# A change to a kernel

A Trainium2 kernel in raw Bass. Each change is traced through the code before it is run; then its result is given, and at the end why.

## The inputs

From the reference program:

~~~python
D_MODEL = 1024
BATCH = 1
SEQ = 256
DEPTH = 2
D_MIX = D_MODEL
HG_HEADS = 4
HG_WIDTH = D_MIX // 4
HG_HEAD_DIM = HG_WIDTH // HG_HEADS
HG_KEY_DIM = 64
HG_CHUNK = 16
LRU_WIDTH = D_MIX // 4
LRU_BLOCKS = 4
LRU_BLOCK_DIM = LRU_WIDTH // LRU_BLOCKS
CONV_WIDTH = 4
LRU_C = 8.0
DA_WIDTH = D_MIX - HG_WIDTH - LRU_WIDTH
DA_HEADS = 4
DA_HEAD_DIM = DA_WIDTH // (2 * DA_HEADS)
Q_BLOCK = 128
D_FF = 3584
N_EXPERTS = 8
TOP_K = 2
N_DENSE = (DEPTH + 1) // 2
N_MOE = DEPTH // 2
DN_ALPHA = (2.0 * DEPTH) ** 0.25
DN_BETA = (8.0 * DEPTH) ** -0.25
EPS = 1e-5
PROJ_SIZES = (HG_HEADS * HG_KEY_DIM, HG_HEADS * HG_KEY_DIM, HG_WIDTH, HG_WIDTH,
              LRU_WIDTH, LRU_WIDTH, DA_WIDTH, DA_WIDTH, DA_WIDTH)
PROJ_SPLITS = tuple(sum(PROJ_SIZES[:i + 1]) for i in range(len(PROJ_SIZES) - 1))
D_PROJ = sum(PROJ_SIZES)
kernel_name = 'hybrid_hgrn2_rglru_diffattn_moe_deepnorm'
~~~

The reference program's inputs, by name, type and shape:

~~~text
x: float32 [1, 256, 1024]
w_in: float32 [2, 1024, 3072]
w_out: float32 [2, 1024, 1024]
hg_lb_logits: float32 [2, 256]
hg_norm_g: float32 [2, 256]
lru_conv_w: float32 [2, 4, 256]
lru_conv_b: float32 [2, 256]
lru_wa: float32 [2, 4, 64, 64]
lru_ba: float32 [2, 256]
lru_wx: float32 [2, 4, 64, 64]
lru_bx: float32 [2, 256]
lru_lambda: float32 [2, 256]
da_lq1: float32 [2, 64]
da_lk1: float32 [2, 64]
da_lq2: float32 [2, 64]
da_lk2: float32 [2, 64]
da_norm_g: float32 [2, 512]
ln1_g: float32 [2, 1024]
ln1_b: float32 [2, 1024]
ln2_g: float32 [2, 1024]
ln2_b: float32 [2, 1024]
ffn_wg: float32 [1, 1024, 3584]
ffn_wu: float32 [1, 1024, 3584]
ffn_wd: float32 [1, 3584, 1024]
router_w: float32 [1, 1024, 8]
moe_wg: float32 [1, 8, 1024, 3584]
moe_wu: float32 [1, 8, 1024, 3584]
moe_wd: float32 [1, 8, 3584, 1024]
~~~

## The kernel

This version passes the check below. Parts that the changes do not touch are left out, as marked.

~~~python
import math
from contextlib import ExitStack
import concourse.bass as bass
from concourse import mybir
P = 128
SLOT_RAW = 3
SLOT_SPLIT = 3
AHEAD = 3
PIECE = 2048
FAR = -3.0e38
def decoder_trunk(nc, x, w_in, w_out, hg_lb_logits, hg_norm_g, lru_conv_w, lru_conv_b, lru_wa, lru_ba,
                  lru_wx, lru_bx, lru_lambda, da_lq1, da_lk1, da_lq2, da_lk2, da_norm_g,
                  ln1_g, ln1_b, ln2_g, ln2_b, ffn_wg, ffn_wu, ffn_wd, router_w, moe_wg, moe_wu, moe_wd, out):
# ... lines 14 to 16 left out
    _, SEQ, D = x.shape
    DEPTH = w_in.shape[0]
    TB = SEQ // P
    DC = D // P
    NCOL = w_in.shape[2] // 256
    F = ffn_wg.shape[2]
    FB = F // 512
# ... lines 24 to 33 left out
    assert (SEQ, D, DEPTH, NCOL, FB * 512, E) == (256, 1024, 2, 12, 3584, 8)
# ... lines 35 to 38 left out
    N_MIX = NCOL + len(OUT_ORDER)
    N_FFN = 6 * FB
    MIX0 = [l * (N_MIX + N_FFN) for l in range(DEPTH)]
    DENSE0 = MIX0[0] + N_MIX
    MOE0 = MIX0[1] + N_MIX
    NB = FB // 2 + 1
    ITEM0 = MOE0 + 12
    SEAM0 = ITEM0 + N_FFN - 14
    RING, ONCE, FIRST = 14, 7, 2
    assert N_FFN % RING == 0 and N_FFN % SLOT_SPLIT == 0
    TURN = N_FFN // FB
    assert TURN % SLOT_RAW == 0 and TURN % SLOT_SPLIT == 0
    C_LB, C_HGN, C_CW, C_CB, C_BA, C_BX, C_LAM, C_DAN, N_VEC = 0, 4, 8, 24, 28, 32, 36, 40, 48
    ctx = ExitStack()
    with ctx:
        def sb(name, shape, dt=f32, where=ctx):
            return where.enter_context(nc.sbuf_tensor(name, shape, dt))
# ... lines 56 to 62 stand in the diff
        mixT_hi = sb("mixT_hi", [P, DC * SEQ], f32r)
        with ExitStack() as places:
            once_t = [sb(f"once{k}", [P, PIECE], f32, places) for k in range(SLOT_SPLIT + 2)]
        w_hi = [sb(f"w_hi{k}", [P, PIECE], f32r) for k in range(SLOT_SPLIT)]
        mixT_lo = sb("mixT_lo", [P, DC * SEQ], f32r)
        actT_lo = sb("actT_lo", [P, DC * SEQ], f32r)
        raw = ring_t[0:SLOT_RAW]
        norm_gb = sb("norm_gb", [P, 2, D])
        xres = sb("xres", [P, TB, D])
        ident = sb("ident", [P, P])
        ident_alpha = sb("ident_alpha", [P, P])
        iota_row = sb("iota_row", [P, P])
        before = sb("before", [P, P], bf16)
# ... lines 76 to 85 left out
        with ExitStack() as places:
            gate_a = sb("gate_a", [P, DEPTH, 2, P], f32, places)
            gate_x = sb("gate_x", [P, DEPTH, 2, P], f32, places)
# ... lines 89 to 105 left out
        with ExitStack() as mixer_only:
# ... lines 107 to 138 left out
            dv = [run[n][:, :].rearrange("p (t n) -> p t n", t=TB) for n in (2, 1)]
            prob1 = shared[:, :, :].rearrange("p a n -> p (a n)").rearrange(
                "p (m h k) -> p m h k", m=2, h=DA_HEADS)
            prob0 = sides_t[:, :, :].rearrange("p m (h k) -> p m h k", h=DA_HEADS)
            hsq, hout = rel
# ... lines 144 to 150 stand in the diff
        once_more.append(sb("once_more1", [P, PIECE]))
        hid_sig = sb("hid_sig", [P, 1024])
        hid1 = sb("hid1", [P, 512])
        picked_next = sb("picked_next", [P, SEQ + 1])
        logit = sb("logit", [P, TB, E])
# ... lines 156 to 181 left out
        with ExitStack() as places:
            first_t = [sb(f"first{k}", [P, PIECE], f32, places) for k in range(FIRST)]
        with ExitStack() as places:
            sb("w_hi_above", [P, PIECE], f32, places)
            mix_hi = w_hi + [sb("w_hi3", [P, PIECE], f32r, places)]
        xg_tok = sb("xg_tok", [P, D])
        hid = sb("hid0", [P, 1024])
        keep += [sb(f"keep{n}", [P, 2 * SEQ], bf16) for n in (1, 2)]
        vec_rows = sb("vec_rows", [N_VEC, P])
        sb("first_end", [P, PIECE - 5 * P])
        hid2 = [hid[:, 0:512], hid1[:, :]]
# ... lines 193 to 201 left out
        sel_tmp = sel_area[:, 4 * COLS * E:8 * COLS * E].rearrange("p (k t c e) -> p k t c e", k=2, t=TB, c=COLS)
        above = sel_area[:, 8 * COLS * E:8 * COLS * E + E * E].rearrange("p (a b) -> p a b", a=E)
        def last_bank(t, h):
            return bank[3 if t + h == 0 else 4 + 2 * t + h]
        bank = [ctx.enter_context(nc.psum_tensor(f"bank{k}", [P, 512], f32)) for k in range(8)]
# ... lines 207 to 212 stand in the diff
        x_in = [sem(f"x_in{t}") for t in range(TB)]
        vec_in, gate_in, lam_in, norm_in, rw_in, stored = [
            sem(n) for n in "vec_in gate_in lam_in norm_in rw_in stored".split()]
        consts, consts2, lam_taken, vecT_done, vec_done, lam_exp, lam_done, lamB_done, lx_blank = [
            sem(n) for n in "consts consts2 lam_taken vecT_done vec_done lam_exp lam_done lamB_done lx_blank".split()]
        sums_done, x_ready, xT_done, xT_hi_ready, xT_lo_ready, norm_used = [
            sem(n) for n in "sums_done x_ready xT_done xT_hi_ready xT_lo_ready norm_used".split()]
        taken, f_ready, logf_done, qk_ready, rel_done, exp_done, side_done, level_done, level_taken = [
            sem(n) for n in ("taken f_ready logf_done qk_ready rel_done exp_done side_done "
                             "level_done level_taken").split()]
        xc_ready, gates_done, act_lru, tanh_done, root_in, root_done, gelu_in, gelu_sig, lru_out, lru_hi = [
            sem(n) for n in ("xc_ready gates_done act_lru tanh_done root_in root_done gelu_in gelu_sig "
                             "lru_out lru_hi").split()]
        score_done, score_taken, max_done, prob_done, ratio_done, w_done, wT_done, wT_taken = [
            sem(n) for n in "score_done score_taken max_done prob_done ratio_done w_done wT_done wT_taken".split()]
        hpv_done, hsq_done, hms_done, hstd_done, hgate_done, hout_done, hT_done, hT_hi_ready, mix_lo = [
            sem(n) for n in "hpv_done hsq_done hms_done hstd_done hgate_done hout_done hT_done hT_hi_ready mix_lo".split()]
        dpv_done, dsq_done, dms_done, dstd_done, dout_done, dT_done, dT_hi_ready = [
            sem(n) for n in "dpv_done dsq_done dms_done dstd_done dout_done dT_done dT_hi_ready".split()]
        soft_ready, decay_done, var_done, ln_std = [sem(n) for n in "soft_ready decay_done var_done ln_std".split()]
        d_silu, d_h, d_hi, d_lo = [sem(n) for n in "d_silu d_h d_hi d_lo".split()]
        x_whole, x_whole_end, logit_done, gap_done, gap_exp, m_gate = [
            sem(n) for n in "x_whole x_whole_end logit_done gap_done gap_exp m_gate".split()]
        routed_done, rank_done, items_done, xs_done, xs_free = [
            sem(n) for n in "routed_done rank_done items_done xs_done xs_free".split()]
        m_pick, m_pickT, m_pick_out, m_slot, m_gath, m_xg_tok, m_xgT, m_xg_hi, m_xg_lo, m_back, m_acc = [
            sem(n) for n in ("m_pick m_pickT m_pick_out m_slot m_gath m_xg_tok m_xgT m_xg_hi m_xg_lo "
                             "m_back m_acc").split()]
        m_silu, m_h, m_T, m_T_hi, m_T_lo, m_y_full, m_y_half = [
            sem(n) for n in "m_silu m_h m_T m_T_hi m_T_lo m_y_full m_y_half".split()]
        dve_step, act_step, pool_step = sem("dve_step"), sem("act_step"), sem("pool_step")
        def ring(c, turns=0):
            return c % SLOT_RAW, c % SLOT_SPLIT, 16 * (c // SLOT_RAW + 1) + 16 * (TURN // SLOT_RAW) * turns, c + TURN * turns
        actT = [t[:, :].rearrange("p (c t) -> p c t", c=DC) for t in (actT_hi, actT_lo)]
        xg_hi, xg_lo = actT_lo[:, 0:DC * P], actT_lo[:, DC * P:2 * DC * P]
# ... lines 248 to 261 stand in the diff
            k = c - MOE0 - FIRST - RING
            return k if isinstance(i, int) and i == 0 and 0 <= k < ONCE else None
        def first_of(c, i):
            return c - MOE0 if isinstance(i, int) and i == 0 and c - MOE0 < FIRST else None
        def early(c, i):
# ... lines 267 to 276 stand in the diff
            return SEAM0 + p if p < 8 else SEAM0 + p + 2 if p < 12 else SEAM0 + p - 32 if p >= 40 else ITEM0 + p - 12
        def lin(p):
            return at(p) - N_FFN if p < 12 else at(p)
        mixT = [t[:, :].rearrange("p (c t) -> p c t", c=DC) for t in (mixT_hi, mixT_lo)]
        x_whole_t = ring_t[SLOT_RAW + AHEAD + SLOT_SPLIT][:, :].rearrange("p (c t) -> p c t", c=DC)
# ... lines 282 to 284 left out
            return actT[k][:, 4 * (q % 2):4 * (q % 2) + 4, q // 2 * P:(q // 2 + 1) * P]
        def round_heads(r):
            return (1, (2 * r, 2 * r + 1)) if r < 2 else (0, tuple(range(DA_HEADS)))
        in_v = w_in.rearrange("l (c p) (b n) -> l b p c n", p=P, n=256)
        out_v = w_out.rearrange("l (q c p) n -> l q p c n", p=P, c=2)
# ... lines 290 to 302 stand in the diff
            def load(c, src, turns=0, reuse=True):
                slot, _, _, n = ring(c, turns)
                if reuse:
                    sp.wait_ge(lo_ready, n - SLOT_RAW + 1)
                dst = raw[slot][:, :].rearrange("p (c n) -> p c n", c=src.shape[1])
                sp.dma_start(dst, src).then_inc(full[slot], 16)
            def load_router():
                sp.dma_start(rw[:, :, :], router_w[0].rearrange("(c p) e -> p c e", p=P)).then_inc(rw_in, 16)
            def load_mixer(l):
                for j in range(NCOL):
                    if l == 0 and j == 0:
                        for t in range(TB):
                            sp.dma_start(xres[:, t, :], x[0, t * P:(t + 1) * P, :]).then_inc(x_in[t], 16)
                        for h in range(2):
                            dst = raw[0][:, h * 1024:(h + 1) * 1024].rearrange("p (c n) -> p c n", c=4)
                            sp.dma_start(dst, in_v[0, ORDER[0], :, 4 * h:4 * h + 4, :]).then_inc(full[0] if h else first_in, 16)
                        for k, v in enumerate((da_lq1, da_lk1, da_lq2, da_lk2)):
                            sp.dma_start(lam_rows[:, k, :], v.rearrange("(a l) d -> a (l d)", a=1)).then_inc(lam_in, 16)
                        continue
                    load(MIX0[l] + j, in_v[l, ORDER[j]], reuse=MIX0[l] + j >= SLOT_RAW)
                    if l and j in FIRST_AT:
                        load_first(FIRST_AT[j])
                for j, q in enumerate(OUT_ORDER):
                    load(MIX0[l] + NCOL + j, out_v[l, q])
# ... lines 327 to 333 stand in the diff
                    sp.wait_ge(used, c - RING - ONCE + 1)
                elif k >= RING:
                    where, landed = once_w[once_of(c, i)], got_once[once_of(c, i)]
                    if k == RING:
                        sp.wait_ge(used, MIX0[1] + NCOL)
                    elif k == RING + SLOT_SPLIT + 2:
                        sp.wait_ge(mix_lo, 4 * DEPTH)
                    elif k == RING + SLOT_SPLIT + 3:
                        sp.wait_ge(dpv_done, DEPTH)
                    else:
                        sp.wait_ge(used, MOE0 + min(k - RING - 3, 0))
                elif k < 0:
                    where, landed = first_t[first_of(c, i)][:, :], got_first[first_of(c, i)]
# ... lines 347 to 365 stand in the diff
                        load_piece(c + q, i, moe_up_v[m][e, :, 2 * q:2 * q + 2, 1024 * b:1024 * b + 1024], first=first)
                else:
# ... lines 368 to 375 stand in the diff
                elif k < ITEM0 + 4 - MOE0:
                    load_up(ITEM0, 1, 0, 1, 0, True, (k % 4,))
                elif k < ITEM0 + 8 - MOE0:
                    load_down(ITEM0 + 4, 0, 0, 0, True, (k % 4,))
                else:
# ... lines 381 to 385 left out
            def load_rest(e, i, last, first=False):
                load_up(ITEM0 + 8, 0, e, 2, i, first, (3,) if first else range(4))
                load_up(ITEM0 + 12, 1, e, 2, i, first)
                load_down(ITEM0 + 16, e, 1, i, first)
                load_up(ITEM0 + 20, 0, e, 3, i, first)
                load_up(ITEM0 + 22, 1, e, 3, i, first)
                load_down(ITEM0 + 24, e, 2, i, first)
# ... lines 393 to 401 left out
            with sp.Fori(0, FB) as fb:
                for h in range(2):
                    for m in range(2):
                        load(DENSE0 + 2 * h + m, up_v[m][2 * fb + h], fb)
                for h in range(2):
# ... lines 407 to 413 stand in the diff
            n_first = sp.value_load(item_i[0:1, 0:1], min_val=1, max_val=1 + OVER)
            def expert(col):
                return sp.value_load(item_i[0:1, bass.ds(col + 1, 1)], min_val=0, max_val=E - 1)
            def next_item(col, next_col, i, last=False):
                e = expert(col)
# ... lines 419 to 421 left out
            with sp.Fori(0, n_first) as i:
# ... lines 423 to 429 left out
            for q in range(2 * TB):
                sp.wait_ge(x_ready, 2 * TB * (2 * DEPTH - 1) + q + 1)
                cols = slice(q % 2 * 512, (q % 2 + 1) * 512)
                sp.dma_start(out[0, q // 2 * P:(q // 2 + 1) * P, cols], xres[:, q // 2, cols]).then_inc(stored, 16)
            sp.wait_ge(stored, 16 * 2 * TB)
        @block.gpsimd
        def _(pool):
# ... lines 437 to 445 left out
            step(pool.memset(ident[:, :], 0.0))
            pool.affine_select(out=ident[:, :], in_=ident[:, :], pattern=[[-1, P]], compare_op=ALU.not_equal,
                               fill=1.0, base=0, channel_multiplier=1).then_inc(consts, 1)
            def load_gates():
                for g, t in ((lru_wa, gate_a), (lru_wx, gate_x)):
                    step(pool.memset(t[:, :, :, :], 0.0))
                    view = g.rearrange("l (c h) i j -> h i (l c) j", h=2)
                    for h in range(2):
                        rows = slice(64 * h, 64 * h + 64)
# ... lines 455 to 461 left out
            for n in range(2 * DEPTH):
# ... lines 463 to 469 left out
                step(pool.tensor_scalar(ident_alpha[:, :], ident[:, :], ALPHA, None, ALU.mult))
# ... lines 471 to 514 left out
        def _(pe):
            def product(o, a, b, first, last):
                pe.matmul(o, a[0], b[0], start=first, stop=False, skip_group_check=True)
                pe.matmul(o, a[1], b[0], start=False, stop=False, skip_group_check=True)
                return pe.matmul(o, a[0], b[1], start=False, stop=last, skip_group_check=True)
            def piece(c, width, turns=0):
                _, k, _, n = ring(c, turns)
                pe.wait_ge(lo_ready, n + 1)
                return [t[:, :].rearrange("p (c n) -> p c n", n=width) for t in (w_hi[k], w_lo[k])]
# ... lines 524 to 531 left out
            def add_residual(first, t, h, start=False):
                pe.matmul(bank[first + 2 * t + h][:, :], ident_alpha[:, :], xres[:, t, h * 512:(h + 1) * 512],
                          start=start, stop=False, skip_group_check=True)
            def transpose_x(n):
                for q in range(2 * TB):
# ... lines 537 to 549 left out
                    for c in range(4):
                        last = pe.transpose(bank[q][:, c * P:(c + 1) * P],
                                            xres[:, t, (4 * h + c) * P:(4 * h + c + 1) * P], ident[:, :])
# ... lines 553 to 570 left out
            def route_x():
                def turn(q):
                    pe.wait_ge(x_ready, 2 * TB * (2 * DEPTH - 2) + q + 1)
                    for c in range(4):
                        last = pe.transpose(bank[q][:, c * P:(c + 1) * P],
                                            xres[:, q // 2, (4 * (q % 2) + c) * P:(4 * (q % 2) + c + 1) * P], ident[:, :])
# ... lines 577 to 595 left out
            def first_projection():
                w = [t[:, :].rearrange("p (c n) -> p c n", n=256) for t in (w_hi[0], w_lo[0])]
                for g in range(2):
                    o, s = bank[0][:, g * 256:(g + 1) * 256], slice(g * P, (g + 1) * P)
# ... lines 600 to 611 left out
                    for c in range(DC):
                        if g == 0 and c % 4 == 0:
                            pe.wait_ge(lo_ready if c else first_lo, 1)
                        last = pe.matmul(o, w[1][:, c, s], actT[0][:, c, :], start=False, stop=c == DC - 1,
                                         skip_group_check=True)
                last.then_inc(used, 1)
            def second_projection():
                pe.wait_ge(hi_ready, 2)
                w = [t[:, :].rearrange("p (c n) -> p c n", n=256) for t in (w_hi[1], w_lo[1])]
                for g in range(2):
                    o, s = bank[1][:, g * 256:(g + 1) * 256], slice(g * P, (g + 1) * P)
# ... lines 623 to 626 left out
                    if g == 0:
                        pe.wait_ge(lo_ready, 2)
# ... lines 629 to 631 left out
                last.then_inc(used, 1)
            def project(l, j):
# ... lines 634 to 655 left out
                last.then_inc(used, 1)
            def level(l, m):
# ... lines 658 to 665 left out
                for c in range(2):
                    if m == HG_LEVELS - 1:
                        for h in range(2):
                            r = slice(64 * h, 64 * h + 64)
# ... lines 670 to 672 left out
                    for t in range(TB):
                        q = 2 * t + c
                        s = slice(c * SEQ + t * P, c * SEQ + (t + 1) * P)
                        for h in range(2):
                            r = slice(64 * h, 64 * h + 64)
# ... lines 678 to 693 left out
            def scores(l, r):
# ... lines 695 to 699 left out
                for h in range(2 if r < 2 else DA_HEADS):
                    for m in range(2):
                        rows = slice(64 * m, 64 * m + 64)
# ... lines 703 to 717 left out
            def out_project(l, j, between=None):
# ... lines 719 to 726 left out
                last.then_inc(used, 1)
            def out_project_attention(l):
                for t in range(TB):
                    for h in range(2):
                        for j in (2, 3):
# ... lines 732 to 736 left out
                            if t and h:
                                last.then_inc(used, 1)
# ... lines 739 to 751 left out
            def transpose_weights(k, w):
                for h in range(DA_HEADS):
                    last = pe.transpose(bank[k][:, h * P:(h + 1) * P], w[:, h, :], ident[:, :])
# ... lines 755 to 757 left out
            for l in range(DEPTH):
                transpose_x(2 * l)
                if l == 0:
                    pe.wait_ge(vec_in, 16 * 8)
                    pe.transpose(bank[7][:, 0:N_VEC], vec_rows[:, :], ident[0:N_VEC, 0:N_VEC]).then_inc(vecT_done, 1)
# ... lines 763 to 788 left out
                for c in range(2):
                    for t in range(TB):
                        last = pe.transpose(bank[4][:, c * SEQ + t * P:c * SEQ + (t + 1) * P],
                                            hout[:, :].rearrange("p (t n) -> p t n", t=TB)[:, t, c * P:(c + 1) * P],
                                            ident[:, :])
# ... lines 794 to 810 left out
                for h in range(DA_HEADS):
                    for t in range(TB):
                        last = pe.transpose(bank[4 + h // 2][:, (h % 2) * SEQ + t * P:(h % 2) * SEQ + (t + 1) * P],
                                            dout[:, t, h * P:(h + 1) * P], ident[:, :])
# ... lines 815 to 823 left out
                def gate_up(fb):
                    for k in range(4):
# ... lines 826 to 835 left out
                        last.then_inc(used, 1)
# ... lines 837 to 841 left out
                with pe.Fori(0, FB - 1) as fb:
                    gate_up(fb)
                    for h in range(2):
# ... lines 845 to 849 left out
                        last.then_inc(used, 1)
                gate_up(FB - 1)
                ws = []
                for h in range(2):
                    ws.append(piece(DENSE0 + 4 + h, D, FB - 1))
                    pe.wait_ge(d_lo, 2 * (FB - 1) + h + 1)
# ... lines 856 to 859 left out
                for n in range(2):
                    for h in range(2):
                        last = down_part(ws[h], h, 1, n)
                        if n:
                            last.then_inc(used, 1)
# ... lines 865 to 875 left out
            def split_piece(f, p, width):
                pe.wait_ge(lo_ready, split_count(f, p))
                return [t.rearrange("p (c n) -> p c n", n=width)
                        for t in (hi_of(f, p)[:, :], ring_lo[slot_of(at(p))])]
            def whole_piece(c, width, i):
                k = first_of(c, i)
                if k is not None:
                    pe.wait_ge(got_first[k], 16)
                    return first_t[k][:, :].rearrange("p (c n) -> p c n", n=width)
                k = once_of(c, i)
# ... lines 886 to 892 stand in the diff
                    w = split_piece(f, p + q, 1024 if wide else 512)
                    for k in range(2 if wide else 4):
                        c = 2 * q + k if wide else 4 * q + k
                        for n in range(2 if wide else 1):
                            last = product(bank[m + n][:, :], [a[:, c, :] for a in xg],
                                           [t[:, k, 512 * n:512 * n + 512] for t in w], c == 0, c == DC - 1)
                    last.then_inc(used, 1)
            def up_half(c0, m, i, wide=True):
                width = 512 if wide else 256
                for q in range(4 if wide else 2):
                    w = whole_piece(c0 + q, 2 * width, i)
                    for k in range(2 if wide else 4):
                        c = 2 * q + k if wide else 4 * q + k
                        for r in range(2):
                            last = pe.matmul(bank[m][HALF * r:HALF * r + HALF, 0:width],
                                             xh[:, c % 4, HALF * (c // 4):HALF * (c // 4) + HALF],
                                             w[:, k, width * r:width * r + width], start=c == 0, stop=c == DC - 1,
                                             skip_group_check=True, tile_position=(0, HALF * r))
                    last.then_inc(used, 1)
# ... lines 912 to 923 stand in the diff
                for d in pieces:
                    w = split_piece(f, p + d, D)
                    for k in range(2):
                        for m in range(2):
                            last = product(bank[4 + m][:, :], [t[:, 2 * d + k, :] for t in hT],
                                           [t[:, k, m * 512:(m + 1) * 512] for t in w],
                                           first and d + k == 0, False)
                    last.then_inc(used, 1)
            def down_half(c, n, i, wide=True, first=False, pieces=range(4), hTh=hTh):
                pe.wait_ge(m_T_lo, n)
                for d in pieces if wide else range(2):
                    w = whole_piece(c + d, D, i)
                    r, j = (d // 2, d % 2) if wide else (d, 0)
                    for k in range(2):
                        for m in range(2):
                            last = pe.matmul(bank[4][HALF * m:HALF * m + HALF, :],
                                             hTh[:, 2 * j + k, HALF * r:HALF * r + HALF],
                                             w[:, k, m * 512:(m + 1) * 512],
                                             start=first and d + k == 0, stop=False, skip_group_check=True,
                                             tile_position=(0, HALF * m))
                    last.then_inc(used, 1)
            def take_pick(n):
                pe.wait_ge(m_gate, n)
                for t in range(TB):
                    pe.transpose(bank[3][:, t * P:(t + 1) * P], pick[:, t, :], ident[:, :])
# ... lines 949 to 969 left out
            def transpose_gathered_full(n):
                pe.wait_ge(m_xg_tok, n)
                for c in range(DC):
                    last = pe.transpose(bank[6 + c // 4][:, c % 4 * P:(c % 4 + 1) * P],
                                        xg_tok[:, c * P:(c + 1) * P], ident[:, :])
                last.then_inc(m_xgT, 1)
            def transpose_gathered_half(n, rows=xg_tok):
                pe.wait_ge(m_xg_tok, n)
                for c in range(4):
                    last = pe.transpose(bank[7][:, c * P:(c + 1) * P], rows[:, c * P:(c + 1) * P], ident[:, :])
# ... lines 980 to 986 left out
            def scatter_half(g):
                pe.wait_ge(m_y_half, g + 1)
                for t in range(TB):
                    for h in range(2):
                        rows = slice(HALF * h, HALF * h + HALF)
                        pe.matmul(bank[4 + 2 * t + h][:, :], pickT[rows, t * P:(t + 1) * P],
                                  y_tok[rows, 0:512], start=True, stop=True).then_inc(m_back, 1)
            def full_item(i, f):
                n = NB * i
                pe.wait_ge(m_h, n + 1)
                up_full(f, 12, 2, pieces=(0, 1))
                pe.wait_ge(m_acc, 4 * i + 4)
                turn_full(n + 1)
                up_full(f, 12, 2, pieces=(2, 3))
                down_full(f, 16, n + 1, first=True)
# ... lines 1002 to 1015 left out
            def half_first(i):
                n = NB * i
# ... lines 1018 to 1020 left out
                down_half(ITEM0 + 4, n + 1, i, first=True)
# ... lines 1022 to 1026 left out
            def half_last(i, gather, transpose_gathered):
                n = NB * i
# ... lines 1029 to 1035 left out
            def last_half(i, g):
                n = NB * i
                half_first(i)
                for t in range(TB):
                    for h in range(2):
                        pe.matmul(last_bank(t, h)[:, :], ident[:, :], xres[:, t, h * 512:(h + 1) * 512],
# ... lines 1042 to 1046 left out
                down_half(ITEM0 + 24, n + 3, i, pieces=(0, 1))
                turn_half(n + 4, False)
                down_half(ITEM0 + 24, n + 3, i, pieces=(2,))
                down_half(ITEM0 + 24, n + 3, i, pieces=(3,))
                down_half(SEAM0, n + 4, i, False, hTh=hT_last)
                pe.wait_ge(m_y_half, g + 1)
                for t in range(TB):
                    for h in range(2):
                        rows = slice(HALF * h, HALF * h + HALF)
# ... lines 1056 to 1060 left out
            def seam_full_half(i, f):
                n = NB * i
# ... lines 1063 to 1071 left out
            def seam_half_full(i, g, f_next):
                n = NB * i
# ... lines 1074 to 1084 left out
            def seam_half_half(i, g):
                n = NB * i
# ... lines 1087 to 1099 left out
            up_half(MOE0, 0, 0)
            up_half(MOE0 + 4, 1, 0)
            pe.wait_ge(m_silu, 1)
            up_half(MOE0 + 8, 0, 0)
# ... lines 1104 to 1124 left out
        def _(act):
# ... lines 1126 to 1130 left out
            def hi(c, turns=0):
                slot, k, landed, n = ring(c, turns)
                act.wait_ge(full[slot], landed)
                if c >= SLOT_SPLIT:
                    act.wait_ge(used, n - SLOT_SPLIT + 1)
                act.activation(w_hi[k][:, :], raw[slot][:, :], ACT.Copy).then_inc(hi_ready, 1)
            def first_part(h):
                s = slice(h * 1024, (h + 1) * 1024)
                act.wait_ge(full[0] if h else first_in, 16)
                act.activation(w_hi[0][:, s], raw[0][:, s], ACT.Copy).then_inc(hi_ready if h else first_hi, 1)
# ... lines 1141 to 1147 left out
            def xT_hi(n, parts=range(2 * TB)):
                for q in parts:
# ... lines 1150 to 1172 left out
            def recurrent_gates(l):
                act.wait_ge(gates_done, l + 1)
                for c in range(2):
                    s = slice(c * SEQ, (c + 1) * SEQ)
# ... lines 1177 to 1185 left out
                for c in range(2):
                    s = slice(c * SEQ, (c + 1) * SEQ)
# ... lines 1188 to 1197 left out
            for l in range(DEPTH):
# ... lines 1199 to 1210 left out
                for j in range(NCOL):
# ... lines 1212 to 1214 left out
                    act.wait_ge(used, MIX0[l] + j + 1)
# ... lines 1216 to 1221 left out
                    elif kind == HF:
                        act.activation(logf[:, :], b[:, :], ACT.Sigmoid)
                        done = act.activation(hk[:, :], b[:, :], ACT.Sigmoid, scale=-1.0)
                    elif kind == HI:
                        done = act.activation(hv[:, :, :], b3, ACT.Copy)
                    elif kind == HG:
                        act.activation(hgate, b3, ACT.Copy)
                        done = act.activation(hgate_sig, b3, ACT.Sigmoid)
                    elif kind == LX:
# ... lines 1231 to 1233 left out
                    elif kind == LG:
# ... lines 1235 to 1238 left out
                    elif kind in (DQ, DQ + 1):
                        h = 2 * (kind - DQ)
                        done = act.activation(dq[:, h:h + 2, :], b3, ACT.Copy)
                    elif kind in (DK, DK + 1):
# ... lines 1243 to 1258 left out
                    if j == 8:
                        act.wait_ge(lru_out, l + 1)
                        act.activation(mixT_hi[:, 2 * SEQ:4 * SEQ], lr[:, :], ACT.Copy).then_inc(lru_hi, 1)
# ... lines 1262 to 1275 left out
                for c in range(2):
                    last = act.activation(mixT_hi[:, c * SEQ:(c + 1) * SEQ], bank[4][:, c * SEQ:(c + 1) * SEQ],
# ... lines 1278 to 1290 left out
                for h in range(DA_HEADS):
                    last = act.activation(mixT_hi[:, (4 + h) * SEQ:(5 + h) * SEQ],
# ... lines 1293 to 1309 left out
                def hidden(fb, h):
                    act.wait_ge(used, DENSE0 + 2 * h + 2 + TURN * fb)
                    act.activation(hid_sig[:, 0:512], bank[2 * h][:, :], ACT.Silu).then_inc(d_silu, 1)
                    act.wait_ge(d_h, 2 * fb + h + 1)
                    act.activation(mixT_hi[:, h * 512:(h + 1) * 512], hid2[h], ACT.Copy).then_inc(d_hi, 1)
# ... lines 1315 to 1321 left out
                with act.Fori(0, FB - 1) as fb:
                    blocks(fb)
                    hi(DENSE0 + 7, fb)
                blocks(FB - 1)
                norm_std(1, 0)
                hi(DENSE0 + 7, FB - 1)
# ... lines 1328 to 1330 left out
            act.wait_ge(x_ready, 2 * TB * (2 * DEPTH - 1))
            for t in range(TB):
                act.activation(xs[:, t, :], xres[:, t, :], ACT.Copy).then_inc(xs_done, 1)
            act.wait_ge(gap_done, 1)
            act.activation(gates[:, 0, :], gates[:, 3, :], ACT.Exp).then_inc(gap_exp, 1)
# ... lines 1336 to 1342 stand in the diff
                act.wait_ge(used, done)
                act.wait_ge(m_h, n - 1)
                for k in range(2 if wide else 1):
                    last = act.activation(hid_sig[:, k * 512:(k + 1) * 512], bank[k][:, :], ACT.Silu)
                last.then_inc(m_silu, 1)
            def silu_half(n, done, wide=True, first=False):
                act.wait_ge(used, done)
                if not first:
                    act.wait_ge(m_h, n - 1)
                width = 512 if wide else 256
                act.activation(hid_sig[:, 0:width], bank[0][:, 0:width], ACT.Silu).then_inc(m_silu, 1)
            def turned_full(n, wide=True):
                act.wait_ge(m_T, n)
                for k in range(2 if wide else 1):
# ... lines 1357 to 1377 left out
            def output_full(n, done):
                act.wait_ge(used, done)
# ... lines 1380 to 1383 left out
            def output_half(n, done):
                act.wait_ge(used, done)
                act.wait_ge(m_slot, n)
                act.activation(y_tok[:, 0:512], bank[4][:, :], ACT.Copy, scale=gate_slot[:, :]).then_inc(m_y_half, 1)
            def full_item(i, f):
                n, c = NB * i, N_FFN * i
# ... lines 1390 to 1410 left out
            def half_first(i):
                n, c = NB * i, N_FFN * i
                silu_half(n + 2, SILU_AT[1] + c)
                silu_half(n + 3, SILU_AT[2] + c)
            def half_last(i, rows=None):
                n, c = NB * i, N_FFN * i
# ... lines 1417 to 1426 left out
            def seam_full_half(i, f):
                n, c = NB * i, N_FFN * i
# ... lines 1429 to 1434 left out
            def seam_half_full(i, f_next):
                n, c = NB * i, N_FFN * i
# ... lines 1437 to 1445 left out
            def seam_half_half(i):
                n, c = NB * i, N_FFN * i
# ... lines 1448 to 1453 left out
            silu_half(1, MOE0 + 4, first=True)
# ... lines 1455 to 1476 left out
            act.wait_ge(used, SEAM0 + 2 + N_FFN * i)
# ... lines 1478 to 1482 left out
        def _(dve):
# ... lines 1484 to 1488 left out
            def lo(c, turns=0):
                slot, k, _, n = ring(c, turns)
                dve.wait_ge(hi_ready, n + 1)
                dve.tensor_tensor(w_lo[k][:, :], raw[slot][:, :], w_hi[k][:, :].bitcast(f32),
                                  ALU.subtract).then_inc(lo_ready, 1)
# ... lines 1494 to 1524 left out
            def residual_norm(n, first, count_used):
                def sums(t, h):
                    return bank[first + 2 * t + h]
                for t in range(TB):
                    for h in range(2):
                        if t and h:
                            dve.wait_ge(used, count_used)
# ... lines 1532 to 1555 left out
            def take_level(l, m):
                dve.wait_ge(level_done, HG_LEVELS * l + m + 1)
                w = 1 << max(m - 1, 0)
                for h in range(2):
# ... lines 1560 to 1564 left out
                    if m == 0:
                        mask = ident[:, :].unsqueeze(1).to_broadcast((P, 4, P))
# ... lines 1567 to 1610 left out
            def scale_heads(first, heads, width, o):
                for t in range(TB):
                    s = bank[first + t][:, 0:heads * width].rearrange("p (g w) -> p g w", w=width)
# ... lines 1614 to 1645 left out
            for l in range(DEPTH):
                m0 = MIX0[l]
                if l == 0:
                    xT_lo(0)
                    for h in range(2):
                        part = slice(h * 1024, (h + 1) * 1024)
                        dve.wait_ge(hi_ready if h else first_hi, 1)
                        dve.tensor_tensor(w_lo[0][:, part], raw[0][:, part], w_hi[0][:, part].bitcast(f32),
                                          ALU.subtract).then_inc(lo_ready if h else first_lo, 1)
# ... lines 1655 to 1659 left out
                for c in range(2 if l else 0):
                    s = slice(c * SEQ, (c + 1) * SEQ)
# ... lines 1662 to 1664 left out
                for c in range(2 if l else 0):
                    s = slice(c * SEQ, (c + 1) * SEQ)
# ... lines 1667 to 1677 left out
                for j in range(4):
                    made = []
                    for c in range(2):
                        w = vec[:, C_CW + 8 * l + 2 * j + c:C_CW + 8 * l + 2 * j + c + 1]
                        src = lx[:, c, j:j + SEQ]
                        if j == 0:
                            b = vec[:, C_CB + 2 * l + c:C_CB + 2 * l + c + 1]
                            last = mark(dve.tensor_scalar(xc[:, c, :], src, w, b, ALU.mult, ALU.add))
                        else:
                            dve.wait_ge(dve_step, conv_step[c])
                            last = mark(dve.scalar_tensor_tensor(xc[:, c, :], src, w, xc[:, c, :], ALU.mult, ALU.add))
# ... lines 1689 to 1692 left out
                for m in range(1, HG_LEVELS):
# ... lines 1694 to 1717 left out
                    if m in (5, 6):
                        s = slice((m - 5) * SEQ, (m - 4) * SEQ)
# ... lines 1720 to 1723 left out
                    if m == 7:
                        dve.wait_ge(lru_hi, l + 1)
                        s = slice(2 * SEQ, 4 * SEQ)
                        dve.tensor_tensor(mixT_lo[:, s], lr[:, :], mixT_hi[:, s].bitcast(f32),
# ... lines 1728 to 1752 left out
                for c in range(2):
                    s = slice(c * SEQ, (c + 1) * SEQ)
                    g = vec[:, C_HGN + 2 * l + c:C_HGN + 2 * l + c + 1]
                    last = dve.scalar_tensor_tensor(mixT_lo[:, s], bank[4][:, s], g, mixT_hi[:, s].bitcast(f32),
# ... lines 1757 to 1767 left out
                for h in range(DA_HEADS):
                    if h % 2 == 0:
                        dve.wait_ge(dT_hi_ready, 2 * l + h // 2 + 1)
                    s = slice((4 + h) * SEQ, (5 + h) * SEQ)
                    last = dve.scalar_tensor_tensor(mixT_lo[:, s], bank[4 + h // 2][:, (h % 2) * SEQ:(h % 2 + 1) * SEQ],
                                                    da_g[:, 4 * l + h:4 * l + h + 1], mixT_hi[:, s].bitcast(f32),
# ... lines 1774 to 1783 left out
                def hidden(fb, h):
# ... lines 1785 to 1787 left out
                    s = slice(h * 512, (h + 1) * 512)
                    dve.tensor_tensor(mixT_lo[:, s], hid2[h], mixT_hi[:, s].bitcast(f32),
# ... lines 1790 to 1797 left out
                with dve.Fori(0, FB - 1) as fb:
                    blocks(fb)
                    lo(DENSE0 + 7, fb)
                blocks(FB - 1)
                residual_norm(1, 4, DENSE0 + N_FFN)
                xT_lo(2)
                lo(DENSE0 + 7, FB - 1)
# ... lines 1805 to 1829 left out
            choose_rows(slice(0, 1), iota_half[:, :])
# ... lines 1831 to 1843 left out
            choose_gates(slice(0, 1))
# ... lines 1845 to 1900 left out
            def lo_part(f, p):
                slot = slot_of(at(p))
                dve.wait_ge(hi_ready, split_count(f, p))
                dve.tensor_tensor(ring_lo[slot], ring_w[slot], hi_of(f, p)[:, :].bitcast(f32),
                                  ALU.subtract).then_inc(lo_ready, 1)
            def hidden_full(n, done, wide=True):
                dve.wait_ge(m_silu, n)
                dve.wait_ge(used, done)
                for k in range(2 if wide else 1):
                    s = slice(k * 512, (k + 1) * 512)
                    last = dve.tensor_tensor(hid[:, s], hid_sig[:, s], bank[2 + k][:, :], ALU.mult)
                last.then_inc(m_h, 1)
            def hidden_half(n, done, wide=True):
                dve.wait_ge(m_silu, n)
                dve.wait_ge(used, done)
                width = 512 if wide else 256
                dve.tensor_tensor(hid[:, 0:width], hid_sig[:, 0:width], bank[1][:, 0:width], ALU.mult).then_inc(m_h, 1)
            def turned_full(f, b, wide=True):
                for k in range(2 if wide else 1):
                    s = slice(k * 512, (k + 1) * 512)
# ... lines 1921 to 1923 left out
            def turned_half(n, wide=True, to=2, hTh=hTh):
                dve.wait_ge(m_T, n)
                k = 4 if wide else 2
                dve.tensor_copy(hTh[:, 0:k, :].rearrange("p k r -> p (k r)"), bank[to][:, 0:k * P]).then_inc(m_T_lo, 1)
# ... lines 1928 to 1930 left out
            def gathered_full(f):
                for k in range(2):
                    s = slice(k * 512, (k + 1) * 512)
# ... lines 1934 to 2008 left out
            dve.wait_ge(used, MOE0 + 1)
# ... lines 2010 to 2061 left out
~~~

## The check

Each version is built for the chip and then run in the instruction-level simulator with its race detector on. The run must end, and the outputs must be finite and agree with the reference within bounds. A version can fail by a data race, a semaphore race, a deadlock, NaN or inf, wrong values, a read of memory that it has not written, or a refusal by the build. The simulator fills memory that was never written with NaN and refuses most reads of bytes that still belong to an earlier tile.

## Change 1, to the kernel above

~~~diff
--- before.py
+++ after.py
@@ -56,7 +56,12 @@
         def sem(name):
             return ctx.enter_context(nc.semaphore(name))
         with ExitStack() as places:
-            ring_t = [sb(f"raw{k}", [P, PIECE], f32, places) for k in range(SLOT_RAW + AHEAD + SLOT_SPLIT + 2)]
+            ring_t, pair_t = [], {}
+            for name, n in (("raw0", 2), ("raw2", 1), ("raw3", 1), ("raw4", 2), ("raw6", 2), ("raw8", 1), ("raw9", 1),
+                            ("raw10", 1)):
+                t = sb(name, [P, n * PIECE], f32, places)
+                ring_t += [t[:, k * PIECE:(k + 1) * PIECE] for k in range(n)]
+                pair_t[name] = t[:, :]
         part_t = [sb(f"part{k}", [P, PIECE], f32r) for k in range(SLOT_RAW + AHEAD)]
         w_lo = [sb(f"w_lo{k}", [P, PIECE], f32r) for k in range(SLOT_SPLIT)]
         actT_hi = sb("actT_hi", [P, DC * SEQ], f32r)
@@ -144,7 +149,9 @@
             dsq = shared[:, 0:2, :]
             dout = shared[:, 2:4, :]
         with ExitStack() as places:
-            extra_t = [sb(f"extra{k}", [P, PIECE], f32, places) for k in range(3)]
+            extra_t = [sb("extra0", [P, PIECE], f32, places)]
+            pair_t["extra1"] = sb("extra1", [P, 2 * PIECE], f32, places)[:, :]
+            extra_t += [pair_t["extra1"][:, k * PIECE:(k + 1) * PIECE] for k in range(2)]
         extra_part = [sb(f"extra_part{k}", [P, PIECE], f32r) for k in range(3)]
         once_more = [sb("once_more0", [P, PIECE])]
         gate_slot = sb("gate_slot", [P, 1])
@@ -207,6 +214,7 @@
         full = [sem(f"full{k}") for k in range(SLOT_RAW)]
         first_in, first_hi, first_lo = sem("first_in"), sem("first_hi"), sem("first_lo")
         got = [sem(f"got{k}") for k in range(RING)]
+        got_pair = {k: sem(f"got_pair{k}") for k in (1, 5, 7, 9)}
         got_once = [sem(f"got_once{k}") for k in range(ONCE)]
         got_first = [sem(f"got_first{k}") for k in range(FIRST)]
         hi_ready, lo_ready, used = sem("hi_ready"), sem("lo_ready"), sem("used")
@@ -248,14 +256,13 @@
         hT_hi, hT_lo = mixT_lo[:, 0:8 * P], mixT_lo[:, 8 * P:16 * P]
         xg = [t.rearrange("p (c t) -> p c t", c=DC) for t in (xg_hi, xg_lo)]
         hT = [t.rearrange("p (c t) -> p c t", c=8) for t in (hT_hi, hT_lo)]
-        places = [SLOT_RAW + k for k in range(AHEAD)] + [(MOE0 + k) % SLOT_RAW for k in range(SLOT_RAW)] + [
-            SLOT_RAW + AHEAD + (MOE0 + k) % SLOT_SPLIT for k in range(SLOT_SPLIT)] + [
-            SLOT_RAW + AHEAD + SLOT_SPLIT + 1, SLOT_RAW + AHEAD + SLOT_SPLIT]
-        parts = part_t + w_lo + [actT_hi, mixT_hi]
-        ring_w = [ring_t[k][:, :] for k in places]
+        parts = part_t + w_lo + [actT_hi, mixT_hi] + extra_part
+        tiles = ring_t + extra_t
+        places = [3, 4, 5, 11, 2, 0, 1, 12, 13, 6, 7, 8, 10, 9]
+        assert MOE0 % SLOT_RAW == 2 and MOE0 % SLOT_SPLIT == 2 and len(places) == RING
+        ring_w = [tiles[k][:, :] for k in places]
         ring_lo = [parts[k][:, :] for k in places]
-        ring_w[SLOT_RAW + AHEAD:SLOT_RAW + AHEAD] = [t[:, :] for t in extra_t]
-        ring_lo[SLOT_RAW + AHEAD:SLOT_RAW + AHEAD] = [t[:, :] for t in extra_part]
+        PAIRS = {1: "raw4", 5: "raw0", 7: "extra1", 9: "raw6"}
         once_w = [once_t[SLOT_SPLIT + 1][:, :]] + [once_t[(MOE0 + k) % SLOT_SPLIT][:, :] for k in range(SLOT_SPLIT)] + [
             once_t[SLOT_SPLIT][:, :]] + [t[:, :] for t in once_more]
         def once_of(c, i):
@@ -267,10 +274,25 @@
             return isinstance(i, int) and i == 0 and c - MOE0 - FIRST < RING
         def slot_of(c, i=None):
             return c - MOE0 - FIRST if early(c, i) else (c - MOE0 - FIRST - ONCE) % RING
-        def landed_at(c, i):
-            if early(c, i):
-                return 16
-            return 16 * ((c - MOE0 - FIRST - ONCE) // RING + 1) + 16 * (N_FFN // RING) * i
+        def first_time(c, i):
+            return isinstance(i, int) and i == 0 and c - MOE0 < FIRST + RING + ONCE
+        def paired(p):
+            return 16 <= p < 20 or 28 <= p < 32 or 38 <= p < 40
+        def steady(p):
+            return (p - FIRST - ONCE) % RING
+        def landing(c, i):
+            if first_time(c, i):
+                return got[slot_of(c, i)], 16
+            item, p = divmod(c - MOE0, N_FFN)
+            if paired(p):
+                a = steady(p) - p % 2
+                turns = [q for q in range(0, N_FFN, 2) if paired(q) and steady(q) == a]
+                signal, had = got_pair[a], 0
+            else:
+                turns = [q for q in range(N_FFN) if not paired(q) and steady(q) == steady(p)]
+                signal, had = got[steady(p)], 1
+            had += sum(q <= p for q in turns) - sum(q < FIRST + RING + ONCE for q in turns) + item * len(turns)
+            return signal, 16 * had + 16 * len(turns) * i
         SILU_AT = [SEAM0 + 4, ITEM0, ITEM0 + 12, ITEM0 + 22]
         HID_AT = [SEAM0 + 8, ITEM0 + 4, ITEM0 + 16, ITEM0 + 24]
         def at(p):
@@ -290,13 +312,15 @@
         up_v = [w[0].rearrange("(c p) (b n) -> b p c n", p=P, n=256) for w in (ffn_wg, ffn_wu)]
         down_v = ffn_wd[0].rearrange("(q c p) n -> q p c n", p=P, c=2)
         moe_up_v = [w[0].rearrange("e (c p) n -> e p c n", p=P) for w in (moe_wg, moe_wu)]
-        moe_down_v = moe_wd[0].rearrange("e (q p c) n -> (e q) p (c n)", p=P, c=2)
+        moe_pair_v = moe_wd[0].rearrange("e (q p c) n -> (e q) p (c n)", p=P, c=4)
+        moe_end_v = moe_wd[0].rearrange("e (q p c) n -> (e q) p (c n)", p=P, c=2)
         def split_count(f, p):
             return MOE0 + N_FFN * f + p + 1
         def hi_of(f, p):
             return mix_hi[(N_FFN * f + p) % len(mix_hi)]
-        def hid_cols(k):
-            return slice(256 * (k // 2) + k % 2, 256 * (k // 2 + 1), 2)
+        def hid_cols(k, wide):
+            n = 4 if wide else 2
+            return slice(P * n * (k // n) + k % n, P * n * (k // n + 1), n)
         block = ctx.enter_context(nc.Block())
         @block.sync
         def _(sp):
@@ -327,7 +351,7 @@
             def load_piece(c, i, src, flat=False, first=False):
                 k = c - MOE0 - FIRST
                 slot = slot_of(c, 0 if first else i)
-                where, landed = ring_w[slot], got[slot]
+                where, landed = ring_w[slot], None if c < MOE0 + FIRST and first else landing(c, 0 if first else i)[0]
                 if not first or k >= 2 * RING + ONCE:
                     sp.wait_ge(used, c + N_FFN * i - RING + 1)
                 elif k >= RING + ONCE:
@@ -347,19 +371,29 @@
                     sp.wait_ge(d_lo, 2 * FB)
                     if k == -1:
                         sp.wait_ge(rel_done, 8 * (DEPTH - 1) + 1)
-                elif AHEAD <= k < AHEAD + SLOT_RAW:
-                    sp.wait_ge(lo_ready, MOE0 + k - AHEAD - SLOT_RAW + 1)
-                elif AHEAD + SLOT_RAW <= k < AHEAD + SLOT_RAW + 2:
+                elif places[k] in (2, 0, 1):
+                    sp.wait_ge(lo_ready, MOE0 - 2 + (places[k] - 2) % SLOT_RAW)
+                elif places[k] in (11, 12):
                     sp.wait_ge(score_done, 3 * DEPTH)
                     sp.wait_ge(mix_lo, 4 * (DEPTH - 1) + 1)
-                elif k == AHEAD + SLOT_RAW + 2:
+                elif places[k] == 13:
                     sp.wait_ge(wT_done, 3 * DEPTH)
-                elif AHEAD + SLOT_RAW + 3 <= k < RING - 1:
-                    sp.wait_ge(used, MOE0 + min(k - RING + 3, 0))
-                elif k == RING - 1:
+                elif places[k] in (8, 6, 7):
+                    sp.wait_ge(used, MOE0 - 2 + (places[k] - 8) % SLOT_SPLIT)
+                elif places[k] == 10:
+                    sp.wait_ge(used, MOE0)
+                elif places[k] == 9:
                     sp.wait_ge(logit_done, TB)
                 dst = where if flat else where.rearrange("p (c n) -> p c n", c=src.shape[1])
                 sp.dma_start(dst, src).then_inc(landed, 16)
+            def load_pair(c, i, src, first):
+                at_end = c + 1 - MOE0
+                if first and at_end < FIRST + 2 * RING + ONCE:
+                    sp.wait_ge(used, c + 1 - FIRST - RING - ONCE + 1)
+                else:
+                    sp.wait_ge(used, c + 1 + N_FFN * i - RING + 1)
+                a = steady(c - MOE0)
+                sp.dma_start(pair_t[PAIRS[a]], src).then_inc(got_pair[a], 16)
             def load_up(c, m, e, b, i, first=False, pieces=range(4)):
                 if b < NB - 1:
                     for q in pieces:
@@ -368,8 +402,16 @@
                     for q in range(2):
                         load_piece(c + q, i, moe_up_v[m][e, :, 4 * q:4 * q + 4, 1024 * b:1024 * b + 512], first=first)
             def load_down(c, e, b, i, first=False, pieces=range(4)):
-                for d in pieces if b < NB - 1 else range(2):
-                    load_piece(c + d, i, moe_down_v[2 * FB * e + 4 * b + d], True, first)
+                if b == NB - 1:
+                    for d in range(2):
+                        load_piece(c + d, i, moe_end_v[2 * FB * e + 4 * b + d], True, first)
+                    return
+                for d in pieces:
+                    src = moe_pair_v[FB * e + 2 * b + d // 2]
+                    if not paired(c + d - MOE0) or first_time(c + d, 0 if first else i):
+                        load_piece(c + d, i, src[:, d % 2 * PIECE:(d % 2 + 1) * PIECE], True, first)
+                    elif d % 2 == 0:
+                        load_pair(c + d, i, src, first)
             def load_first(k):
                 if k < ITEM0 - MOE0:
                     load_up(MOE0 + k // 4 * 4, k // 4 % 2, 0, k // 8, 0, True, (k % 4,))
@@ -407,7 +449,7 @@
                     load(DENSE0 + 4 + h, down_v[2 * fb + h], fb)
             load_router()
             load_mixer(1)
-            for k in (16, 8, 9, 5, 10, 6, 22, 11, 17, 7, 21, 12, 18, 13, 19, 14, 20, 15):
+            for k in (16, 5, 9, 6, 10, 7, 22, 13, 17, 8, 21, 11, 18, 12, 19, 14, 20, 15):
                 load_first(k)
             load_rest(0, 0, False, True)
             sp.wait_ge(items_done, 1)
@@ -886,7 +928,8 @@
                 if k is not None:
                     pe.wait_ge(got_once[k], 16)
                     return once_w[k].rearrange("p (c n) -> p c n", n=width)
-                pe.wait_ge(got[slot_of(c, i)], landed_at(c, i))
+                signal, n = landing(c, i)
+                pe.wait_ge(signal, n)
                 return ring_w[slot_of(c, i)].rearrange("p (c n) -> p c n", n=width)
             def up_full(f, p, m, wide=True, pieces=range(4)):
                 for q in pieces if wide else range(2):
@@ -912,12 +955,12 @@
             def turn_full(n, wide=True):
                 pe.wait_ge(m_h, n)
                 for k in range(8 if wide else 4):
-                    last = pe.transpose(bank[6 + k // 4][:, k % 4 * P:(k % 4 + 1) * P], hid[:, hid_cols(k)], ident[:, :])
+                    last = pe.transpose(bank[6 + k // 4][:, k % 4 * P:(k % 4 + 1) * P], hid[:, hid_cols(k, wide)], ident[:, :])
                 last.then_inc(m_T, 1)
             def turn_half(n, wide=True, to=2):
                 pe.wait_ge(m_h, n)
                 for k in range(4 if wide else 2):
-                    last = pe.transpose(bank[to][:, k * P:(k + 1) * P], hid[:, hid_cols(k)], ident[:, :])
+                    last = pe.transpose(bank[to][:, k * P:(k + 1) * P], hid[:, hid_cols(k, wide)], ident[:, :])
                 last.then_inc(m_T, 1)
             def down_full(f, p, n, pieces=range(4), first=False):
                 pe.wait_ge(m_T_lo, n)
@@ -1336,7 +1379,8 @@
             def hi_part(f, p, i):
                 c = at(p)
                 back = lin(p) - lin(p - len(mix_hi)) if p >= len(mix_hi) else RING
-                act.wait_ge(got[slot_of(c)], landed_at(c, i))
+                signal, n = landing(c, i)
+                act.wait_ge(signal, n)
                 act.wait_ge(used, c + N_FFN * i - back + 1)
                 act.activation(hi_of(f, p)[:, :], ring_w[slot_of(c)], ACT.Copy).then_inc(hi_ready, 1)
             def silu_full(n, done, wide=True):
~~~

### Trace

**Step 1. The hunks in order.**
- Allocation of `ring_t`: raw0/1, raw4/5 and raw6/7 become double tiles held in `pair_t`; the entries of `ring_t` become slices.
- `extra_t`: extra1/2 become one double tile.
- Semaphores: new `got_pair` for slots 1, 5, 7, 9.
- `places`, `parts`, `tiles`, `PAIRS`: the ring slots are reordered.
- `landed_at` becomes `first_time`, `paired`, `steady`, `landing`.
- `moe_pair_v` (c=4), `moe_end_v` (c=2), and `hid_cols(k, wide)`.
- `load_piece`: the semaphore comes from `landing`, and the first-use waits are keyed by `places[k]`.
- New `load_pair`; `load_down` splits between single and paired loads.
- Order of the `load_first` list.
- `whole_piece` and `hi_part` wait on `landing`; `turn_full` and `turn_half` pass `wide`.

**Step 2. Constants.** FB = 7, so N_FFN = 42. N_MIX is 12 plus the length of `OUT_ORDER`; with `q` of width 256 over 1024 rows that is 4, giving 16. MIX0 = [0, 58], DENSE0 = 16, MOE0 = 74, ITEM0 = 86, SEAM0 = 114. 74 % 3 = 2, so the new assert holds. RING 14, ONCE 7, FIRST 2. Below, p means c − 74.

**Step 3. Do the slots match their tiles?** `places = [3, 4, 5, 11, 2, 0, 1, 12, 13, 6, 7, 8, 10, 9]`. Slots 1,2 are raw4,5; slots 5,6 are raw0,1; slots 7,8 are tiles 12,13 (extra1); slots 9,10 are raw6,7. All four agree with `PAIRS`. `parts` has 6 + 3 + 2 + 3 entries, in the same index order as `tiles`. The total allocated size is unchanged (11 and 3 pieces), and element offsets stay 2048 apart. `raw[slot][:, :]` on a slice is still a legal view.

**Step 4. First-use waits.** Old k=3 waited for `lo_ready` 72 for raw2; new `places[k] == 2` gives 74 − 2 + 0 = 72. For raw0, (−2) % 3 = 1 gives 73, and raw1 gives 74, as before. Tiles 8, 6, 7 get `used` 72, 73, 74. Tile 10 gets 74; tiles 11 and 12 keep `score_done`, 13 keeps `wT_done`, 9 keeps `logit_done`. Each former guard follows its tile.

**Step 5. Layout of down weights.** `moe_pair_v` puts row 512q + 4p + c on partition p. Piece d, inner k, reads row 512(d//2) + 4p + 2(d%2) + k. `hid_cols(k, True)` for chunk K = 2d+k is `slice(512*(K//4) + K%4, 512*(K//4+1), 4)`: 128 columns, the same rows. In the half path, r = d//2 and j = d%2 select chunk 2j+k of column half r, again 512r + 4p + 2j + k. The narrow block uses n = 2 and `moe_end_v[14e + 12 + d]`, rows 256d + 2p + k; that agrees too. A pair is 4096 floats into a `[P, 2 * PIECE]` tile.

**Step 6. Landing counts.** Slot 7 pairs: turns q = 16, 30. On the first item p=16 is a once piece, so p=30 gives 2 − 1 = 1, a wait for 16. At i=1, p=16 gives 0 + 16·2 = 32, the second pair load. Singles, slot 0: q = 9, 23, 37; p=2 loaded first, p=23 gives 1 + 2 − 1 = 2, p=37 gives 3, offset 51 (item 1, p=9) gives 4. Slot 5: q = 0, 14; offset 42 gives 1 + 1 − 2 + 2 = 2. Slot 9: q = 4, 32; p=32 gives 2. The counts follow the loads, and 36, 37 sit in slots 13 and 0, so they rightly stay single.

**Step 7. What frees a slot for a pair?** The lines are

`if first and at_end < FIRST + 2 * RING + ONCE:`
`sp.wait_ge(used, c + 1 - FIRST - RING - ONCE + 1)`

On the first item the pairs are p=28, 30 and 38. For p=28, c = 102 and at_end = 29 < 37, so this branch is taken. `steady(28)` = 19 % 14 = 5: the DMA fills slots 5 and 6. Who held these? Under `early`, the slot is p − 2, so the holders are p=7 and p=8, 21 pieces earlier. Freeing p=8 (c = 82) needs `used` >= 83. The single load's line gives exactly that for c = 103: `sp.wait_ge(used, c - RING - ONCE + 1)` = 103 − 21 + 1 = 83. The pair waits for 102 + 1 − 2 − 14 − 7 + 1 = 81. That covers only pieces p=0 to 6.

**Step 8. Does another wait cover the missing two?** SP reaches the pair inside `load_rest(0, 0, False, True)`. The loads just before are p=23 and p=24..27; p=27 waits `used` >= 101 − 21 + 1 = 81, no more. `sp.wait_ge(items_done, 1)` comes after `load_rest`. The once pieces wait at most for about MOE0. So at `used` = 81 SP may issue the pair.

What does PE do then? `up_half(MOE0 + 4, 1, 0)` consumes p=4..7, one `used` each, and p=7 is read by the matmuls after `used` reaches 81. `whole_piece` hands them `ring_w[5]`, the raw0 tile. Then `pe.wait_ge(m_silu, 1)` and `up_half(MOE0 + 8, ...)` reads p=8 from `ring_w[6]`. Both reads are after the increment that releases the DMA, and nothing makes the DMA wait for them. The DMA runs on its own engines, and the Trainium skill's DMA page says the ordering an author has is a wait placed before issue.

**Step 9. The next pair.** p=30 (c = 104) waits 83, p=0..8 consumed, but slots 7 and 8 hold p=9 and p=10, which need 85. Same shortfall of FIRST. The pair at p=38 has at_end 39, takes the else branch: 113 + 0 − 14 + 1 = 100, so c = 99 (p=25), the last holder of slot 2, is consumed. Steady pairs are guarded.

**Step 10. Remaining places.** `load_piece` passes None only for `first_of` pieces, which then set `got_first`. Strided transposes keep 128 columns. The loop arguments of `next_item` are left out; nothing above depends on them.

**Step 11. Weighing.** Layout, counts and tile mapping hold. The first-item pair loads are released two pieces early, so a DMA write to raw0 and extra1 is unordered with PE reads of p=7, 8, 9 and 10. That is a missing order on every schedule; the race detector should report it before any wrong value is compared. The forecast is a data race.

Verdict before the run: it fails with a data race (chance of passing: 4 in 100).

### Result

The version failed with a data race.

~~~text
RaceCondition: Single-core race (core 0)
WRITE(raw0) without proper synchronization with prior op READ(raw0) which is PE instruction #3530, but this WRITE is only synchronized with PE instructions through #3529. The current op is SDMA packets on HWDGE queue of SP (qSPDynamicHW) engines 0,1,2,3,4,5,6,7,8,9,10,11,12,13,14,15 (#110 on engine 0).
Prior Instruction I-5012 :  PE Matmult wait:S[got5]>=16 out=[dt.float32@bank1_set:[[512, 64], [1, 512]]] in=[dt.float32@raw0_set:[[4096, 128], [1, 512]], dt.float32@xh_set+320:[[512, 128], [1, 64]]] start_tensor_calc=False stop_tensor_calc=False tile_size=(128, 64) tile_position=(0, 0) 
Current Instruction I-231 :  SP DMACopy wait:S[used]>=81 out=[dt.float32@raw0_set:[[4096, 128], [1, 4096]]] in=[dt.float32@in_moe_wd_set+1048576:[[4096, 128], [1, 4096]]] queue=qSPDynamicHW mode=Copy oob_is_err=True cce_op=AluOpType.bypass single_packet=False ant_dge_precooked=True  update:S[got_pair5]+=16
~~~

## Trying a fix

Step 7 found this fault. The message's SP wait of 81 on `used` and its `got_pair5` belong to the pair at p=28; the matmul waiting on `got5` reads p=7 from raw0. Removing the extra `- FIRST` gives 83, and 85 for the pair of step 9.

~~~diff
--- before.py
+++ after.py
@@ -390,5 +390,5 @@
                 at_end = c + 1 - MOE0
                 if first and at_end < FIRST + 2 * RING + ONCE:
-                    sp.wait_ge(used, c + 1 - FIRST - RING - ONCE + 1)
+                    sp.wait_ge(used, c + 1 - RING - ONCE + 1)
                 else:
                     sp.wait_ge(used, c + 1 + N_FFN * i - RING + 1)
~~~

The pair at p=28 now waits for 83, past p=7 and p=8, and the pair at p=30 for 85, past p=9 and p=10. These equal the waits of single loads of p=29 and p=31, so a deadlock is unlikely: the pieces they wait for are already loaded. Landing counts do not move. The remaining risk is a second fault that the race hid, in later pair counts or in left-out lines; the recounted slots and layouts speak against it. Chance of passing: 88 in 100.

The patched version passed the check.

The pass confirms that waits of 83 and 85 leave no reported race or deadlock, and that counts and layouts hold in the simulator; the patched version was not run on a chip. The patch cures the fault without excess order: each wait covers the pair's last piece, and all pairs stay. It gives up only the premature overlap. The printed code shows no other place to mend: the pair at p=38 takes the `else` branch, whose 100 already suffices.

## Why change 1 failed

The deciding rule comes from the slot arithmetic: an early piece sits in slot p − FIRST and its successor in (p − FIRST − ONCE) % RING, so FIRST cancels and the previous holder is RING + ONCE pieces back. Before the change, `sp.wait_ge(used, c - RING - ONCE + 1)` in `load_piece` guarded each load separately. A chip is exposed too: nothing keeps the DMA from overwriting weights that PE has yet to read, though how often that happens is not run.

The trace in hindsight. The forecast was right, and by the true cause. Steps 7 and 8 decided it, and both hold: the first computed the shortfall, the second found no other wait on SP.

Step 2 rested on the left-out `OUT_ORDER`; the wait value in the message agrees with MOE0 = 74. Step 10 left the loop arguments of `next_item` unread. Step 9's second early pair, p=30, is not named in the message, since the run stopped first; the patched version mends it by the same line, and no run tested it alone. The pass also supports steps 3 to 6 as far as the simulator goes: tile mapping, row layout and landing counts.

To carry over. When single loads into a ring are merged into a double load, recompute the slot-free wait for the pair's last piece from the slot maps of the old and new holder, and compare it with the single load's wait for that same piece.
